# A change to a kernel

A Trainium2 kernel in raw Bass. Each change is traced through the code before it is run; then its result is given, and at the end why.

## The inputs

From the reference program:

~~~python
D_MODEL = 1024
BATCH = 1
SEQ = 512
DEPTH = 1
HG_HEADS = 4
HG_KDIM = 128
HG_VDIM = 128
HG_KWIDTH = HG_HEADS * HG_KDIM
HG_WIDTH = HG_HEADS * HG_VDIM
DA_HEADS = 4
DA_HEAD_DIM = 64
DA_WIDTH = DA_HEADS * 2 * DA_HEAD_DIM
MIX_WIDTH = HG_WIDTH + DA_WIDTH
IN_SIZES = (HG_KWIDTH, HG_KWIDTH, HG_WIDTH, HG_WIDTH, DA_WIDTH, DA_WIDTH, DA_WIDTH)
IN_WIDTH = sum(IN_SIZES)
D_FF = -(-8 * D_MODEL // (3 * 256)) * 256
CHUNK = 64
Q_BLOCK = 128
EPS = 1e-6
N_MOD = 6
HEAD_DIM = 64
NSA_HEADS = 8
NSA_KV_GROUPS = 2
NSA_REP = NSA_HEADS // NSA_KV_GROUPS
SB_HEADS = 8
CMP_BLOCK = 32
CMP_STRIDE = 16
CMP_HIDDEN = 2 * HEAD_DIM
SEL_BLOCK = 64
SEL_TOPK = 8
WINDOW = 512
SEL_Q_CHUNK = 64
D_FF_2 = -(-8 * D_MODEL // (3 * 256)) * 256
RMS_EPS = 1e-6
NEG_INF = -1e30
FORCE_PRIORITY = 1e4
ATTN_SCALE = 1.0 / math.sqrt(HEAD_DIM)
NSA_Q_DIM = NSA_HEADS * HEAD_DIM
NSA_KV_DIM = 6 * NSA_KV_GROUPS * HEAD_DIM
NSA_GATE_DIM = 3 * NSA_HEADS
SB_QKV_DIM = 3 * SB_HEADS * HEAD_DIM
def setup_inputs(seed=0):
    out = dict(first_inputs(seed))
    for name, value in second_inputs(seed + 1).items():
        if name != "x":
            out[name + "_2"] = value
    return out
def setup_inputs(seed=0):
    import zlib
    import numpy as np
    out = dict(_drawn_inputs(seed))
    spreads = {}
    factors = {'b_ada': 4.121,
     'norm1_w': 7.383,
     'hgrn_gnorm_w': 8.0,
     'diff_lambda_q1': 4.001,
     'diff_lambda_k1': 64.0,
     'diff_lambda_q2': 64.0,
     'diff_subln_w': 64.0,
     'norm2_w': 8.0,
     'cmp_pos_k_2': 200.0,
     'cmp_pos_v_2': 23.843,
     'diff_lambda_k2': 8.0}
    for name, (base, spread) in spreads.items():
        noise = np.random.default_rng([zlib.crc32(name.encode()), seed]).standard_normal(out[name].shape)
        drawn = base * np.exp(spread * noise) if base else spread * noise
        out[name] = __import__('jax').numpy.asarray(drawn.astype(out[name].dtype))
    for name, factor in factors.items():
        out[name] = (out[name] * factor).astype(out[name].dtype)
    return out
~~~

## The kernel

This version passes the check below. Parts that the changes do not touch are left out, as marked.

~~~python
import itertools
from contextlib import ExitStack
import concourse.bass as bass
from concourse import mybir
F32 = mybir.dt.float32
F32R = mybir.dt.float32r
I32 = mybir.dt.int32
ALU = mybir.AluOpType
ACT = mybir.ActivationFunctionType
AX_X = mybir.AxisListType.X
ds = bass.ds
P = 128
T = 512
NT = T // P
D = 1024
KT = D // P
F = 2816
FT = F // P
HEADS1 = 4
NSA_H, GROUPS, REP, HD = 8, 2, 4, 64
NCMP, CPAD, CSTRIDE, CBLOCK = 31, 32, 16, 32
EPS = 1e-6
BIG = -1.0e30
SCALE = HD ** -0.5
INV = 1.0 / SCALE
LAMBDA_INIT = 0.2
LEVELS = [64, 32, 16, 8, 4, 2, 1]
SPANS = [1, 2, 4, 8, 16, 32, 64]
HALF = T // 2
CHUNK_AT = [0, 1, 3, 2]
DOFF = {1: 0, 2: 512, 4: 768, 8: 896, 16: 960, 32: 992, 64: 1008, 128: 1016}
ZOFF = [0, 128, 384, 768]
ZLEN = [P * (i + 1) for i in range(NT)]
ZW = sum(ZLEN)
SQ_ROOT = D ** -0.5
CLAMP, SQ_SCALE, SQ_BACK, SQ_OVER = 2.0 ** 64, 2.0 ** -34, 2.0 ** 68, 2.0 ** 60
# ... lines 37 to 43 stand in the diff
def plan():
    order = [
        Phase("in1", 4, 2, 2, 0), Phase("a1", 7, 2, 2, 0), Phase("da1", 1, 6, 6, 0),
        Phase("out1a", 1, 8, 0, 3), Phase("out1", 1, 8, 0, 8), Phase("ff1", 22, 2, 1, 0), Phase("down1", 4, 6, 0, 2),
        Phase("kc2", 1, 2, 2, 0), Phase("qa2", 2, 2, 2, 0), Phase("kv2", 1, 5, 5, 0), Phase("b2", 6, 2, 2, 0),
        Phase("gate2", 4, 2, 2, 0), Phase("mergeA", 4, 2, 0, 2), Phase("mergeB", 4, 4, 2, 2),
        Phase("out2", 4, 2, 0, 2), Phase("ff2", 22, 2, 1, 0), Phase("down2", 4, 6, 0, 2),
    ]
    u, a, d = 0, 0, 2
    for ph in order:
        ph.u0, ph.a0, ph.d0 = u, a, d
        u, a, d = u + ph.iters * ph.units, a + ph.iters * ph.act, d + ph.iters * ph.dve
    return {ph.name: ph for ph in order}, u
def build(nc, t_in, out):
    PH, UNITS = plan()
    ctx = ExitStack()
    with ctx:
        base = 1280
        here = [base]
        def at(name, shape, dt=F32, where=None):
            n = 4
            for s in shape[1:]:
                n *= s
            off = here[0] if where is None else where
            if where is None:
                here[0] += (n + 31) // 32 * 32
            return nc.alloc_sbuf_tensor_at(name, shape, dt, offset=off)
        res = at("res", [P, KT, T])
        u_at = here[0]
        uh = at("uh", [P, KT, T], F32R)
        ul = at("ul", [P, KT, T], F32R)
        wraw = at("wraw", [P, 2, KT * P])
        wh = at("wh", [P, 2, KT * P], F32R)
        wl = at("wl", [P, 2, KT * P], F32R)
        a_at = here[0]
        ada = at("ada", [P, MSLOTS, D])
        scb = at("scb", [P, 2, D])
        ident = at("ident", [P, P])
        ones = at("ones", [P, P])
        vt1 = at("vt1", [P, P])
        vt2 = at("vt2", [P, P])
        mod1 = at("mod1", [P, 48])
# ... lines 86 to 98 left out
        ada0 = at("ada0", [P, FSLOTS, D], where=r_at + 28 * K2)
# ... lines 100 to 189 left out
        f_in = [sem(f"f_in{n}") for n in range(FRONT)]
        ada0_in, ada_in = [sem(f"ada0_in{n}") for n in range(FSLOTS)], [sem(f"ada_in{n}") for n in range(MSLOTS)]
        x_sq, x_add, x_sum, x_std, x_col = sem("x_sq"), sem("x_add"), sem("x_sum"), sem("x_std"), sem("x_col")
        x_rstd, xn_ok, gain0_ok, x_t = sem("x_rstd"), sem("xn_ok"), sem("gain0_ok"), sem("x_t")
        mod_done = sem("mod_done")
# ... lines 195 to 199 left out
        drain_a, drain_v = sem("drain_a"), sem("drain_v")
# ... lines 201 to 208 left out
        g_f, g_k, g_d, g_q = sem("g_f"), sem("g_k"), sem("g_d"), sem("g_q")
# ... lines 210 to 231 left out
        ADA = [t_in[n] for n in ("w_ada", "w_ada_2")]
        DOWN = [(0, 8), (8, 16), (16, 22)]
        def unit_source(name, i, c, snap):
# ... lines 235 to 237 left out
                return w[bass.ds(snap(n), 1), :, a * P:b * P].rearrange("o p x -> (o p) x"), b - a
            if name in TILES:
                return tile(W["w_in"], TILES[name][i * PH[name].units + c])
            if name in ("out1a", "out1"):
                half = 0 if name == "out1a" else NT
                return tile(W["w_out"], c, half, half + NT)
            if name == "out2":
                return tile(W["w_out_2"], i * 2 + c)
            if name in ("ff1", "ff2"):
                return tile(W[("w_ffn_gate", "w_ffn_up")[c] + ("" if name == "ff1" else "_2")], i)
            if name in ("down1", "down2"):
                return tile(W["w_ffn_down" if name == "down1" else "w_ffn_down_2"], i * 2 + c // 3, *DOWN[c % 3])
            if name == "qa2":
                return tile(W["w_in_2"], i * 2 + c)
            if name in ("kc2", "kv2"):
                return tile(W["w_in_2"], 4 + (c if name == "kc2" else KV_PARTS[c]))
            if name == "b2":
                return tile(W["w_in_2"], i * 2 + (11 + c))
            i0 = 4 if name == "mergeB" else 0
            if name != "mergeA" and c < 2:
                return tile(W["w_in_2"], i + (23 + 8 * c + i0))
            return tile(W[("w_proj_a_2", "w_proj_b_2")[c % 2]], i + i0, 0, 4)
        KV_PARTS = (6, 2, 4, 3, 5)
        NSA_TILES, ATT_TILES = 24, 36
        PARTS = ((0, 1), (2,), (3,))
        B2_UNITS, GATE_UNITS = 12, 8
        PORTIONS = [12] * ATT_TILES + [24] * 2
        FILL = {}
        for m_, n_ in enumerate(PORTIONS):
            done_ = sum(PORTIONS[:m_])
            FILL[m_] = (done_ // 24, done_ % 24, done_ % 24 + n_)
        def work(m):
            if m < NSA_TILES:
                return m // 6, (m // 3) % 2, PARTS[m % 3]
            return 4 + (m - NSA_TILES) // 3, None, PARTS[m % 3]
        def span_of(m):
            return 512 if m % 3 == 2 else 384
        def place(m, i):
            first = P if i == 1 else 0
            return slice(first, first + ZLEN[i])
        def closes(m):
            if not 0 <= m < ATT_TILES:
# ... lines 280 to 292 stand in the diff
            MOD_AFTER[PH["ff1"].u0 + 2 * n_ + 2] = [40 + 2 * n_, 41 + 2 * n_]
        for n_ in range(12):
            MOD_AFTER[PH["down1"].u0 + 2 * n_ + 2] = [84 + n_]
        TILES = {"in1": [4, 0, 5, 6, 7, 8, 1, 9], "a1": [2, 10, 3, 11, 16, 20, 12, 13, 14, 15, 24, 17, 21, 25],
                 "da1": [18, 22, 26, 19, 23, 27]}
        DRAINED = {}
        for name_ in TILES:
            for n_, tile_ in enumerate(TILES[name_]):
                DRAINED[tile_] = PH[name_].a0 + n_ + 1
        A1_UNITS, STEPS, SLOTS = len(TILES["a1"]), 8 * HEADS1, 4 * HEADS1 + 4
        SLOT_END = [KT + (A1_UNITS - 1) * KT * (p + 1) // SLOTS for p in range(SLOTS)]
        def done_in(n):
            return sum(end < KT * (n + 1) for end in SLOT_END) if n else -1
        DRAIN_AT = {done_in(n) + 1: n for n in range(A1_UNITS)}
        SPLIT_IN, SPLIT_AT = {}, {0: 1}
        for n_ in range(2, A1_UNITS):
            t_ = done_in(n_ - 1)
            early = 2 * KT * n_ <= (SLOT_END[t_ - 1] if t_ else KT) + SLOT_END[t_]
            (SPLIT_IN if early else SPLIT_AT)[t_ if early else t_ + 1] = n_
        STEP_OF = [(2 * (p // 16) + p % 2, (p % 16) // 2) for p in range(STEPS)]
        GROWN = [sum(1 if s_ == 0 else 2 for _, s_ in STEP_OF[:p + 1]) for p in range(STEPS)]
        MERGED = [p + 1 + sum(1 for _, s_ in STEP_OF[:p + 1] if s_ == 7) for p in range(STEPS)]
        LAST_STEP = [p for h_ in range(HEADS1) for p in range(STEPS) if STEP_OF[p] == (h_, 7)]
        PACKED = [sum(1 for _, s_ in STEP_OF[:p + 1] if s_ < 7) for p in range(STEPS)]
        TURN_V, TURN_K = {1: 0, 2: 1, 13: 2, 14: 3}, {8: 0, 10: 1, 16: 2, 18: 3}
        SUM_U, HEAD_O = {9: 0, 11: 1, 17: 2, 19: 3}, {11: 0, 12: 1, 18: 2, 20: 3}
# ... lines 319 to 330 stand in the diff
        OUT1_BANKS = [B[n] for n in (0, 2, 3, 1, 4, 5, 6, 7)]
        def spare(m):
            return B[2 + (m + 1) % 2]
        def da_fill(m):
            return DA_FILL.get(m)
        def over(eng, name, body, peel=False, part=None):
            a, b = part or (0, PH[name].iters)
            if peel and a == 0:
                body(0)
                a = 1
            if b == a + 1:
                body(a)
            elif b > a:
                with eng.Fori(a, b) as i:
                    body(i)
        def keys_of(h, m):
            rows = p1[:, 4 + h:6 + h, :].rearrange("p a t -> p (a t)")[:, 0:2 * (HALF + m)]
            halves = rows.rearrange("p (j r) -> p j r", j=2)[:, :, 0:HALF]
            return halves.rearrange("p j (n b i) -> p j n b i", b=2, i=m)[:, :, :, 0, :].rearrange("p j n i -> p n j i")
        def queries_of(h, m, c):
            rows = p1[:, h:h + 2, :].rearrange("p a t -> p (a t)")[:, c * P + m:c * P + m + 2 * (HALF - m)]
            halves = rows.rearrange("p (j r) -> p j r", j=2)[:, ::-1, 0:P]
            return halves.rearrange("p j (n b i) -> p j n b i", b=2, i=m)[:, :, :, 0, :].rearrange("p j n i -> p n j i")
        @block.sync
        def _(sp):
            def load_unit(ph, i, c):
                u = i * ph.units + (ph.u0 + c)
                slot = (ph.u0 + c) % 2
                src, nk = unit_source(ph.name, i, c, sp.snap)
# ... lines 360 to 366 stand in the diff
                t = j % 48
                sp.dma_start(ada[:, j % MSLOTS, :], ADA[j // 48][t * P:(t + 1) * P, :]).then_inc(ada_in[j % MSLOTS], 16)
            def load_mods_behind(u):
                for j in itertools.chain(MOD_AHEAD.get(u - 2, ()), MOD_STATES.get(u - 2, ()), MOD_AFTER.get(u - 2, ())):
                    if j + MSLOTS < 96:
                        load_mod(j + MSLOTS)
            def load_front_mod(q):
                k, tile = q // 2, q // 2 + (0 if q % 2 else KT)
                if q >= FSLOTS:
# ... lines 376 to 381 stand in the diff
            sp.dma_start(vt1[:], t_in["vec_1"]).then_inc(vec_in, 16)
            for j in range(NT):
                sp.dma_start(res[:, 2 * j:2 * j + 2, :],
                             t_in["x"].rearrange("(k p) t -> p k t", p=P)[:, 2 * j:2 * j + 2, :]).then_inc(x_in[j], 16)
            for k in range(KT):
                load_front_mod(2 * k)
                load_front_mod(2 * k + 1)
                if k < FRONT // 2:
                    load_front_unit(2 * k)
                    load_front_unit(2 * k + 1)
                if k == 1:
                    sp.dma_start(lamv[:].rearrange("p a d -> p (a d)"),
                                 t_in["lam"].broadcast_to([P, 4 * HD])).then_inc(lam_in, 16)
                if k == 4:
                    sp.dma_start(vt2[:], t_in["vec_2"]).then_inc(vec_in, 16)
            sp.dma_start(scb[:, 1, :], t_in["c_2"].broadcast_to([P, D])).then_inc(c_land, 16)
            def gemm(name, tail=None):
                ph = PH[name]
                def body(i):
                    for c in range(ph.units):
                        load_unit(ph, i, c)
                        if isinstance(i, int):
                            load_mods_behind(ph.u0 + i * ph.units + c)
                        if c == 1 and tail and isinstance(i, int) and i == 0:
                            tail()
                if name in ("ff1", "down1"):
                    for i in range(ph.iters):
# ... lines 409 to 419 stand in the diff
                load_mods_behind(ph.u0 + n)
            gemm("da1")
            gemm("out1a")
            def compress_weights():
                sp.wait_ge(n_rstd, 2)
                for n, (w1, w2) in enumerate((("cmp_w1_k_2", "cmp_w2_k_2"), ("cmp_w1_v_2", "cmp_w2_v_2"))):
                    sp.dma_start(w1c[:, n], t_in[w1][0].rearrange("(j p) h -> p j h", p=P)).then_inc(c_in, 16)
                    sp.dma_start(w2c[:, 2 * n, :], t_in[w2][0]).then_inc(c_in, 16)
            gemm("out1")
            gemm("ff1")
            gemm("down1")
            gemm("kc2")
            gemm("qa2", tail=compress_weights)
            gemm("kv2")
            gemm("b2")
            gemm("gate2")
            gemm("mergeA")
            gemm("mergeB")
            gemm("out2")
            gemm("ff2")
            gemm("down2")
            for j in (0, 1, 2, 3):
                sp.wait_ge(o_row[j], 2)
                sp.dma_start(out[0, j * P:(j + 1) * P, :], outb[:, j, :]).then_inc(stored, 16)
            sp.wait_ge(stored, 16 * NT)
        @block.gpsimd
        def _(g):
            n = [0]
            def step(ins, signal=const_ok):
                ins.then_inc(signal, 1)
                n[0] += 1
                g.wait_ge(signal, n[0])
            nc.gpsimd.iota(lmask[:, 7, :], [[1, P]], base=0, channel_multiplier=0).then_inc(g_iota, 1)
            nc.gpsimd.iota(lmask[:, 6, :], [[0, P]], base=0, channel_multiplier=1).then_inc(g_iota, 1)
            step(nc.gpsimd.memset(ident[:], 0.0))
            step(nc.gpsimd.affine_select(out=ident[:], in_=ident[:], compare_op=ALU.not_equal, fill=1.0, base=0,
                                         pattern=[[-1, P]], channel_multiplier=1))
            step(nc.gpsimd.memset(ones[:], 1.0))
            step(nc.gpsimd.memset(epst, EPS))
            step(nc.gpsimd.memset(eps2, EPS * EPS))
            def add_square(k, t):
                g.wait_ge(sq_ok, KT * (k - 1) + t + 1)
                if t == 1:
                    if k > 1:
                        g.wait_ge(n_sum, k - 1)
                    nc.gpsimd.tensor_tensor(ssq[:], sq[:, 0], sq[:, 1], ALU.add).then_inc(ssq_ok, 1)
                else:
                    g.wait_ge(ssq_ok, 6 * (k - 1) + t - 1)
                    nc.gpsimd.tensor_tensor(ssq[:], ssq[:], sq[:, t % 2], ALU.add).then_inc(ssq_ok, 1)
            def add_raw_square(t):
                g.wait_ge(sqr_ok, t + 1)
                if t == 1:
                    nc.gpsimd.tensor_tensor(ssr[:], sqr[:, 0], sqr[:, 1], ALU.add).then_inc(ssr_ok, 1)
                else:
                    g.wait_ge(ssr_ok, t - 1)
                    nc.gpsimd.tensor_tensor(ssr[:], ssr[:], sqr[:, t % 2], ALU.add).then_inc(ssr_ok, 1)
# ... lines 476 to 495 left out
            for n, pos in enumerate((POS_K, POS_V)):
# ... lines 497 to 500 left out
                for level, k in enumerate((8, 4, 2, 1)):
                    g.wait_ge(c_pos, 5 * n + level + 1)
                    dst = wpos[:, 0:k] if k > 1 else wfin[:, n:n + 1]
                    nc.gpsimd.tensor_tensor(dst, wpos[:, 0:k], wpos[:, k:2 * k], ALU.add).then_inc(c_pos, 1)
# ... lines 505 to 530 left out
        def _(pe):
# ... lines 532 to 650 left out
            for k in range(KT):
                mm = nc.tensor.transpose(B[k // NT][:, (k % NT) * P:(k % NT + 1) * P],
                                         vt1[:, C_COLS + k:C_COLS + k + 1].broadcast_to([P, P]), ident[:])
# ... lines 654 to 667 left out
            for q in (2, 3):
                pe.wait_ge(ada0_in[q], 16)
                for k in range(KT):
                    mm = nc.tensor.matmul(B[3][:, q - 2:q - 1], ada0[:, q, k * P:(k + 1) * P],
                                          vt1[:, C_COLS + k:C_COLS + k + 1], start=(q == 2 and k == 0),
# ... lines 673 to 682 left out
            for k in range(KT):
                begun = min(2 * k, FRONT)
                for n in range(begun, min(begun + 2, FRONT)):
# ... lines 686 to 691 left out
                for n in range(min(begun + 2, FRONT)):
                    front_tile(n, k)
            def a1_tiles(x0, x1):
                ph = PH["a1"]
# ... lines 696 to 708 left out
            def turn_values(h):
                pe.wait_ge(drain_a, max(FRONT, DRAINED[8 + h]))
# ... lines 711 to 717 left out
            def level_products(p):
# ... lines 719 to 721 left out
                if s_ == 0:
                    pe.wait_ge(drain_a, max(FRONT, DRAINED[h]))
# ... lines 724 to 789 left out
            def da_turn(m):
# ... lines 791 to 797 left out
                if m + 1 in HG_AT:
                    pe.wait_ge(mx_f, HG_AT[m + 1] + 1)
# ... lines 800 to 803 left out
            def da_output(m):
                h, part = divmod(m, 3)
                pe.wait_ge(wt_ok, m + 1)
                if part == 0:
# ... lines 808 to 810 left out
                    else:
                        pe.wait_ge(drain_a, PH["da1"].a0)
# ... lines 813 to 821 left out
            def da_spare(m):
# ... lines 823 to 829 left out
                if m in HG_AT:
                    pe.wait_ge(mx_n, HG_AT[m] + 1)
                    for n, c in enumerate(CHUNK_AT):
                        bank = spare(m)[:, n * P:(n + 1) * P]
                        mm = nc.tensor.transpose(bank if c < 2 else bank[:, ::-1],
                                                 p1[:, 8 + HG_AT[m], c * P:(c + 1) * P], ident[:])
                    mm.then_inc(mx_t, 1)
            def fill1(m, second):
# ... lines 838 to 840 left out
                if m0 == 0 and not second:
                    take(ph, 0, n)
                    if ph.name == "da1" or n == 0:
# ... lines 844 to 846 left out
                    if ph.name == "out1a" and n == 0:
                        pe.wait_ge(mx_l, HEADS1)
                slot, cut = (ph.u0 + n) % 2, m0 + (m1 - m0) // 3
                rh, rl = (uh, ul) if ph.name == "da1" else (mixh, mixl)
# ... lines 851 to 866 left out
            def out1_first(t):
                ph = PH["out1a"]
# ... lines 869 to 1103 left out
        def _(act):
# ... lines 1105 to 1160 left out
            A(vt1[:, C_COLS:C_COLS + KT], vt1[:, C_COLS:C_COLS + KT], ACT.Silu).then_inc(c_silu, 1)
# ... lines 1162 to 1168 left out
            for n in range(2):
                A(scb[:, 0, n * T:(n + 1) * T], B[n][:], ACT.Copy).then_inc(c_wide, 1)
# ... lines 1171 to 1173 left out
            for k in range(KT):
# ... lines 1175 to 1178 left out
                for n in (2 * k, 2 * k + 1):
                    if n < FRONT:
# ... lines 1181 to 1187 left out
                A(tn[:, k % 4], xn[:, k, :], ACT.Identity, bias=mod1[:, k:k + 1],
# ... lines 1189 to 1194 left out
            def a1_drain(n):
                ph = PH["a1"]
                act.wait_ge(unit_done, ph.u0 + n + 1 + U1)
                tile, bank = TILES["a1"][n], B[(ph.u0 + n) % 2]
# ... lines 1199 to 1202 left out
            def a1_rounded(n):
                u = PH["a1"].u0 + n
                act.wait_ge(w_in[u % 2], 16 * (u // 2 + 1 - FRONT // 2))
# ... lines 1206 to 1220 left out
            for t in range(SLOTS + 1):
                if t in DRAIN_AT:
# ... lines 1223 to 1226 left out
                    if TILES["a1"][n] == 15:
# ... lines 1228 to 1267 left out
            for m in range(DA_TILES_N + 3):
                if m - 1 in HG_AT:
                    h = HG_AT[m - 1]
# ... lines 1271 to 1286 left out
                if m in DA_ENDED and DA_FILL[m][0] is PH["da1"]:
                    n = DA_FILL[m][1]
                    act.wait_ge(unit_done, PH["da1"].u0 + n + 1 + U1)
                    A(p1[:, TILES["da1"][n], :], B[1][:], ACT.Copy).then_inc(drain_a, 1)
# ... lines 1291 to 1307 left out
            norm_u(1, mod1[:, 24:32])
            act.wait_ge(c_land, 16)
            A(scb[:, 1, :], scb[:, 1, :], ACT.Silu).then_inc(c_silu, 1)
# ... lines 1311 to 1432 left out
                        act.wait_ge(unit_done, ph.u0 + 4 * (i - 4) + c + 1 + U1)
                        act.wait_ge(y_f, i + Y1)
                        A(ms[:, c], B[c][:], ACT.Sigmoid).then_inc(drain_a, 1)
                act.wait_ge(y_f, i + (Y1 + 1))
                A(yh[:, i, :], yf[:, 0], ACT.Copy).then_inc(y_h, 1)
            nc.scalar.preload_act_table(ACT.Sqrt)
            residual_squares("out2", 3)
            norm_std(3)
            norm_u(3, mod2[:, 24:32])
            ffn("ff2", FT)
            nc.scalar.preload_act_table(ACT.Sqrt)
            final_squares(4)
            norm_std(4)
            act.wait_ge(n_col, 4)
            act.wait_ge(o_c, KT - 1)
            act.wait_ge(o_t, KT)
            for j in (1, 3):
                A(outb[:, j, 0:D - P], outb[:, j, 0:D - P], ACT.Copy, scale=rcol[:, j:j + 1]).then_inc(o_row[j], 1)
                A(outb[:, j, D - P:D], B[5 + j % 2][:, j * P:(j + 1) * P], ACT.Copy, scale=rcol[:, j:j + 1]).then_inc(o_row[j], 1)
        @block.vector
        def _(v):
            V = nc.vector
            seq = [0]
            def split(u, slot, landed=None, nk=KT):
                v.wait_ge(w_in[slot], 16 * (u // 2 + 1 - FRONT // 2) if landed is None else landed)
                if isinstance(u, int) and u < FRONT + 2:
                    v.wait_ge(unit_done, u - FRONT + 1 + U1)
                else:
                    v.wait_ge(unit_done, u - 1 + U1)
                n = nk * P
                V.tensor_copy(wh[:, slot, 0:n], wraw[:, slot, 0:n]).then_inc(w_hi, 1)
                v.wait_ge(w_hi, u + 1)
                V.tensor_tensor(wl[:, slot, 0:n], wraw[:, slot, 0:n], wh[:, slot, 0:n].bitcast(F32),
                                ALU.subtract).then_inc(w_split, 1)
                if isinstance(u, int):
                    for j in MOD_AFTER.get(u, ()):
                        modulation(j)
            def ahead(ph, i, c, nk=KT):
                uc = ph.u0 + c + 1
                landed = None if isinstance(i, int) else i * (8 * ph.units) + 16 * (uc // 2 + 1 - FRONT // 2)
                split(i * ph.units + uc, uc % 2, landed, nk)
# ... lines 1474 to 1480 stand in the diff
                V.tensor_tensor_reduce(ada[:, slot, :], ada[:, slot, :], scb[:, m, :], 1.0, vt[:, t:t + 1],
                                       ALU.mult, ALU.add, modt[:, t:t + 1]).then_inc(mod_done, 1)
            def front_modulation(q):
                t, slot = q // 2 + (0 if q % 2 else KT), q % FSLOTS
# ... lines 1485 to 1490 stand in the diff
                               else (fraw[n - 2][:], fh[n - 2][:], fl[n - 2][:]))
                V.tensor_tensor(lo, raw, hi.bitcast(F32), ALU.subtract).then_inc(w_split, 1)
            def loop(ph, body, part=None):
                a, b = part or (0, ph.iters)
                with v.Fori(a, b) as i:
                    body(i)
            def plain(name, part=None, begun=False):
                ph = PH[name]
                def body(i):
                    for c in range(ph.units):
                        ahead(ph, i, c)
                if begun:
                    for c in range(1, ph.units):
                        ahead(ph, 0, c)
                    part = (1, ph.iters)
                loop(ph, body, part)
            def add_residual(name, gates, skip_last=False):
                ph = PH[name]
                per = ph.units // 2
                def body(i, last=False):
                    for t in range(2):
                        for c in range(per):
                            if not (last and t == 1 and c == per - 1):
                                ahead(ph, i, t * per + c)
                        v.wait_ge(unit_done, i * ph.units + (ph.u0 + (t + 1) * per) + U1)
                        if isinstance(i, int):
                            r, gcol = res[:, 2 * i + t, :], gates[:, 2 * i + t:2 * i + t + 1]
                        else:
                            r = res[:, ds(i * 2 + t, 1), :].rearrange("p a t -> p (a t)")
                            gcol = gates[:, ds(i * 2 + t, 1)]
                        V.scalar_tensor_tensor(r, B[t][:], gcol, r, op0=ALU.mult, op1=ALU.add).then_inc(drain_v, 1)
                if name == "down1":
                    v.wait_ge(mod_done, 48)
                    for i in range(ph.iters):
                        body(i)
                elif not skip_last:
                    loop(ph, body)
                else:
                    with v.Fori(0, ph.iters - 1) as i:
                        body(i)
                    body(ph.iters - 1, last=True)
# ... lines 1532 to 1534 left out
            def norm_u(nu, shift):
                v.wait_ge(gain_ok, nu)
                v.wait_ge(n_rstd, nu)
                for t in range(KT + 1):
# ... lines 1539 to 1543 left out
                    if t:
                        s = t - 1
                        v.wait_ge(n_uh, KT * nu + s + 1)
                        V.scalar_tensor_tensor(ul[:, s, :], tn[:, s % 4], shift[:, s:s + 1],
                                               uh[:, s, :].bitcast(F32), op0=ALU.add,
                                               op1=ALU.subtract).then_inc(n_ul, 1)
            def gains(nu, modt, vt, norm_row, sc_col):
                V.scalar_tensor_tensor(gain[:, nu, :], modt[:, sc_col:sc_col + 8], 1.0,
                                       vt[:, norm_row:norm_row + 8], op0=ALU.add, op1=ALU.mult).then_inc(gain_ok, 1)
# ... lines 1553 to 1597 left out
            def add_x_square(k):
                v.wait_ge(x_sq, k + 1)
                if k == 1:
                    V.tensor_tensor(ssq[:], sqf[:, 0, :], sqf[:, 1, :], ALU.add).then_inc(x_add, 1)
                else:
                    v.wait_ge(x_add, k - 1)
                    V.tensor_tensor(ssq[:], ssq[:], sqf[:, k % 4, :], ALU.add).then_inc(x_add, 1)
# ... lines 1605 to 1608 left out
            def front_columns(k):
                v.wait_ge(c_col, 1)
                for n, t in enumerate((KT + k, k)):
                    V.tensor_tensor(mod1[:, t:t + 1], B[3][:, n:n + 1], vt1[:, t:t + 1], ALU.add).then_inc(mod_done, 1)
                front_factor(k)
            def front_factor(k):
                v.wait_ge(mod_done, 2 * k + 2)
                V.scalar_tensor_tensor(gain[:, 0, k:k + 1], mod1[:, KT + k:KT + k + 1], 1.0,
                                       vt1[:, NORM_A + k:NORM_A + k + 1], op0=ALU.add, op1=ALU.mult).then_inc(gain0_ok, 1)
# ... lines 1618 to 1625 left out
            v.wait_ge(vec_in, 16)
            v.wait_ge(c_wide, 2)
            front_modulation(0)
            v.wait_ge(x_std, 1)
            V.reciprocal(rcol, std).then_inc(x_col, 1)
            front_modulation(1)
            front_factor(0)
            v.wait_ge(x_rstd, 1)
            x_normed(0)
            front_rest(0)
            front_low(0)
            front_rest(1)
            x_normed(1)
            front_columns(1)
            for k in range(1, KT):
                if k < FRONT // 2:
                    front_rest(2 * k)
                    front_rest(2 * k + 1)
                    front_low(k)
                for n in (2 * k, 2 * k + 1):
                    if n < KT:
                        x_normed(n)
                if k + 1 < KT:
                    front_gain(k + 1)
                if k >= FRONT // 2:
                    front_low(k)
                if k == 3:
                    l0, l1 = vt1[:, LB:LB + 4], vt1[:, LB + 4:LB + 8]
                    link(V.tensor_tensor(lsc[:, 0:4], l0, l1, ALU.max))
                    link(V.tensor_tensor(lsc[:, 4:8], l0, lsc[:, 0:4], ALU.subtract))
                    link(V.tensor_tensor(lsc[:, 8:12], l1, lsc[:, 0:4], ALU.subtract))
                    v.wait_ge(lam_in, 16)
                    for m in range(2):
                        link(V.tensor_tensor_reduce(lamv[:, 2 * m, :], lamv[:, 2 * m, :], lamv[:, 2 * m + 1, :], 1.0, 0.0,
                                                    ALU.mult, ALU.add, lsc[:, 20 + m:21 + m]))
                if k == 6:
                    v.wait_ge(setup_a, 1)
                    link(V.tensor_tensor(lsc[:, 12:16], lsc[:, 4:8], lsc[:, 8:12], ALU.add))
                    link(V.reciprocal(lsc[:, 16:20], lsc[:, 12:16]))
                    link(V.tensor_tensor(lbs, lsc[:, 4:8], lsc[:, 16:20], ALU.mult))
                    link(V.tensor_scalar(oml, lbs, -1.0, 1.0, ALU.mult, ALU.add))
# ... lines 1667 to 1672 stand in the diff
                    modulation(j)
                if n + 1 < A1_UNITS:
                    v.wait_ge(unit_done, u - 1 + U1)
                    v.wait_ge(w_hi, u + 1)
                    V.tensor_tensor(wl[:, u % 2, :], wraw[:, u % 2, :], wh[:, u % 2, :].bitcast(F32),
                                    ALU.subtract).then_inc(w_split, 1)
                    for j in MOD_AFTER.get(u, ()):
                        modulation(j)
                else:
                    split(u, u % 2)
            def forget(h):
                fk, f = p1[:, 4 + h, :], fd[:, h, 0:T]
                v.wait_ge(drain_a, DRAINED[4 + h])
                V.tensor_scalar(f, fk, oml[:, h:h + 1], lbs[:, h:h + 1], ALU.mult, ALU.add).then_inc(g_f, 1)
                v.wait_ge(g_f, h + 1)
                V.tensor_scalar(fk, f, -1.0, 1.0, ALU.mult, ALU.add).then_inc(g_k, 1)
            def span_products(p, ms):
                for m in ms:
                    for h in (2 * p, 2 * p + 1):
                        if m > 1:
                            v.wait_ge(g_d, 14 * p + 2 * SPANS.index(m) - 1 + h % 2)
                        sp_ = fd[:, h, DOFF[m]:DOFF[m] + T // m].rearrange("p (n a) -> p n a", a=2)
                        V.tensor_tensor(fd[:, h, DOFF[2 * m]:DOFF[2 * m] + T // (2 * m)], sp_[:, :, 0], sp_[:, :, 1],
                                        ALU.mult).then_inc(g_d, 1)
            def grow(p):
                h, s_ = STEP_OF[p]
                v.wait_ge(g_p, p + 1)
                if s_ == 0:
                    V.tensor_tensor(p1[:, h, :], p1[:, h, :], fd[:, h, 0:T], ALU.mult).then_inc(g_q, 1)
                    return
                m = SPANS[s_ - 1]
                n, d = HALF // m, DOFF[m]
                late = p1[:, h, m:T - m].rearrange("p (j g i) -> p j g i", j=2, i=m)[:, :, 0:n - 1:2, :]
                soon = fd[:, h, d:d + 2 * n + 2].rearrange("p (j g) -> p j g", j=2)[:, :, 0:n:2]
                V.tensor_tensor(late, late, soon.unsqueeze(3).broadcast_to([P, 2, n // 2, m]), ALU.mult).then_inc(g_q, 1)
                rows = p1[:, 4 + h:6 + h, :].rearrange("p a t -> p (a t)")[:, 0:T + 2 * m]
                soon = rows.rearrange("p (j g i) -> p j g i", j=2, i=m)[:, :, 0:n:2, :]
                late = fd[:, h, d + 1:d + 2 * n - 1].rearrange("p (j g) -> p j g", j=2)[:, :, 0:n - 1:2]
                V.tensor_tensor(soon, soon, late.unsqueeze(3).broadcast_to([P, 2, n // 2, m]), ALU.mult).then_inc(g_q, 1)
            def merge(p):
                h, s_ = STEP_OF[p]
# ... lines 1714 to 1729 left out
            def states(h):
# ... lines 1731 to 1735 left out
                for c in (1, 2):
                    v.wait_ge(g_s, 3 * h + c)
                    V.scalar_tensor_tensor(st[:, h % 2, c, :], st[:, h % 2, c - 1, :],
                                           fd[:, h, DOFF[P] + CHUNK_AT[c]:DOFF[P] + CHUNK_AT[c] + 1], B[3][:, c * P:(c + 1) * P],
                                           op0=ALU.mult, op1=ALU.add).then_inc(g_s, 1)
            forget(0)
            split(PH["a1"].u0, 0)
            split(PH["a1"].u0 + 1, 1)
# ... lines 1744 to 1767 left out
            for j in MOD_STATES[PH["da1"].u0 + 1]:
                modulation(j)
            def da_biased(m):
# ... lines 1771 to 1774 left out
                for ab in range(2):
                    for i in parts:
                        c = 2 * i + ab
                        mm = V.tensor_tensor_reduce(z1[2 * (m % 3) + ab][:, place(m, i)],
                                                    B[4 + 2 * (m % 2) + ab][:, place(m, i)],
                                                    dm1[:, 384 - P * i:T], 1.0, -3.0e38, ALU.add, ALU.max,
# ... lines 1781 to 1795 left out
            def da_weights(m):
# ... lines 1797 to 1806 left out
                for i in parts:
                    pp = place(m, i)
                    mm = V.scalar_tensor_tensor(b[:, pp], a[:, pp], rcs[:, 2 * i:2 * i + 1], b[:, pp],
                                                op0=ALU.mult, op1=ALU.add)
# ... lines 1811 to 1825 left out
            def head_normed(h):
                o = p1[:, 8 + h, :] if h < HEADS1 else p1[:, 20 + h, :]
                V.tensor_tensor(o.rearrange("p (c d) -> p c d", c=NT), o.rearrange("p (c d) -> p c d", c=NT),
                                rsh[:, 4 * h:4 * h + 4].unsqueeze(2).broadcast_to([P, NT, P]),
                                ALU.mult).then_inc(mx_n, 1)
            def hg_gated(h, bank):
                v.wait_ge(mx_t, h + 1)
                v.wait_ge(drain_a, DRAINED[15])
                V.scalar_tensor_tensor(p1[:, 12 + h, :], bank[:], vt1[:, GNORM:GNORM + 1], p1[:, 12 + h, :],
                                       op0=ALU.mult, op1=ALU.mult).then_inc(mx_f, 1)
            def da_scaled(h):
                v.wait_ge(mx_t, HEADS1 + h + 1)
                V.tensor_scalar(p1[:, 16 + h, :], (B[2], B[3], B[0], B[2])[h][:], vt1[:, SUBLN:SUBLN + 1],
                                1.0 - LAMBDA_INIT, ALU.mult, ALU.mult).then_inc(mx_f, 1)
            def mix_rest(h):
                v.wait_ge(mx_h, h + 1)
                V.tensor_tensor(mixl[:, h, :], p1[:, 12 + h, :], mixh[:, h, :].bitcast(F32),
                                ALU.subtract).then_inc(mx_l, 1)
            def add_out1(ph, t, bank):
                v.wait_ge(unit_done, ph.u0 + t + 1 + U1)
                V.scalar_tensor_tensor(res[:, t, :], bank[:], mod1[:, 16 + t:17 + t], res[:, t, :],
                                       op0=ALU.mult, op1=ALU.add).then_inc(drain_v, 1)
            def split_out1(name, t):
                u = PH[name].u0 + t
                split(u, u % 2, None, NT)
            v.wait_ge(const_ok, 5 + 2)
            v.wait_ge(g_a, MERGED[STEPS - 1])
            hg, da = slice(0, 16), slice(16, 32)
            for m in range(DA_TILES_N + 3):
                if m - 1 in DA_ENDED and DA_FILL[m - 1][0] is PH["out1a"]:
                    if DA_FILL[m - 1][1] == 0:
                        v.wait_ge(mod_done, 24)
                    add_out1(PH["out1a"], DA_FILL[m - 1][1], B[1])
                if m < DA_TILES_N:
                    if m % 3 == 0:
                        if m:
                            v.wait_ge(zb_ok, 2 * m)
                        next_table(dm1, 0.25)
                    da_biased(m)
                if m == 1:
                    guard_sums(hg, 0)
                if m >= 5 and m % 3 == 2:
                    clamp(m // 3 - 1)
                if 1 <= m <= DA_TILES_N:
# ... lines 1870 to 1877 stand in the diff
                    hg_gated(HG_AT[m], spare(m))
                if m in DA_BEGUN:
                    ph, n = DA_FILL[m][0:2]
                    if ph is PH["da1"] and n < 5:
                        split(ph.u0 + n + 1, (ph.u0 + n + 1) % 2)
                    else:
                        split_out1("out1a", 0 if ph is PH["da1"] else n + 1)
            split_out1("out1a", 4)
            guard_sums(da, 3)
            split_out1("out1a", 5)
            root_sums(da, 3)
            for h in range(HEADS1):
                head_normed(HEADS1 + h)
            split_out1("out1a", 6)
            da_scaled(0)
            da_scaled(1)
            mix_rest(HEADS1)
            split_out1("out1a", 7)
            da_scaled(2)
            mix_rest(HEADS1 + 1)
            da_scaled(3)
            mix_rest(HEADS1 + 2)
            split_out1("out1", 0)
            mix_rest(HEADS1 + 3)
            wf = vt1[:, NORM_F:NORM_F + KT]
            V.tensor_tensor(wfs[:], wf, wf, ALU.mult).then_inc(wf_ok, 1)
            v.wait_ge(wf_ok, 1)
            V.tensor_scalar(wfs[:], wfs[:], 1.0 / D, EPS / D, ALU.mult, ALU.add).then_inc(wf_ok, 1)
            for t in range(KT):
                if t + 1 < KT:
                    split_out1("out1", t + 1)
                else:
                    split(PH["ff1"].u0, PH["ff1"].u0 % 2)
                add_out1(PH["out1"], t, OUT1_BANKS[t])
                if t == 5:
                    v.wait_ge(mod_done, 40)
                    gains(1, mod1, vt1, NORM_B, 32)
            split(PH["ff1"].u0 + 1, (PH["ff1"].u0 + 1) % 2)
            norm_rstd(1)
            norm_u(1, mod1[:, 24:32])
            ffn("ff1", 0)
            v.wait_ge(mod_done, 64)
            v.wait_ge(wf_ok, 3)
            V.scalar_tensor_tensor(gain[:, 2, :], mod2[:, 8:16], 1.0, vt2[:, NORM_A:NORM_A + KT],
                                   op0=ALU.add, op1=ALU.mult).then_inc(wf_ok, 1)
            v.wait_ge(wf_ok, 4)
            V.tensor_tensor(gain[:, 2, :], gain[:, 2, :], wf, ALU.mult).then_inc(gain_ok, 1)
            add_residual("down1", mod1[:, 40:48])
# ... lines 1926 to 1943 left out
            for n in range(2):
# ... lines 1945 to 1947 left out
                V.tensor_scalar(hx[:, n], B[4 + n][:, 0:GROUPS * NCMP], hb[:, n:n + 1], None,
                                ALU.add).then_inc(c_hx, 1)
# ... lines 1950 to 1958 left out
            for b in range(2):
                ins = V.tensor_tensor(zc[:, :, b:NSA_H:2, :],
                                      B[6 + b][:].rearrange("p (i h n) -> p i h n", i=NT, h=REP),
                                      bc[:, :, b:NSA_H:2, :], ALU.add)
# ... lines 1963 to 1974 left out
            clink(V.tensor_reduce(csm, z3, AX_X, ALU.add))
# ... lines 1976 to 2002 left out
            def pair_biased(m):
# ... lines 2004 to 2007 left out
                for ab in range(2):
                    if m >= 3:
                        v.wait_ge(a_t, 2 * (m - 3) + ab + 1)
                    for i in parts:
                        c = 2 * i + ab
                        mm = V.tensor_tensor_reduce(zt[2 * (m % 3) + ab][:, place(m, i)],
                                                    B[4 + 2 * (m % 2) + ab][:, place(m, i)],
                                                    (dm3 if ab else dm2)[:, 384 - P * i:T], 1.0, -3.0e38,
                                                    ALU.add, ALU.max, mxs[:, c:c + 1])
# ... lines 2017 to 2033 left out
            def pair_masked(m):
                parts = work(m)[2]
                v.wait_ge(a_z, m + 1)
                for ab in range(2):
                    for i in parts:
                        zd = B[4 + 2 * (m % 2) + ab][:, place(m, i).stop - P:place(m, i).stop]
                        mm = V.tensor_tensor(zd, zd, nst[:], ALU.add)
# ... lines 2041 to 2082 left out
            for i in range(KT):
# ... lines 2084 to 2097 left out
                V.tensor_tensor(yf[:, 0], ms[:, 0], ms[:, 1], ALU.add).then_inc(y_f, 1)
# ... lines 2099 to 2128 left out
def kernel(**inputs):
# ... lines 2130 to 2163 left out
    for name, a in laid.items():
        a = _np.ascontiguousarray(a)
        arrays[f"in_{name}_dram"] = a
        t_in[name] = nc.dram_tensor(f"in_{name}_dram", a.shape, _mybir.dt.from_np(a.dtype), kind="ExternalInput").ap()
# ... lines 2168 to 2171 left out
~~~

## The check

Each version is built for the chip and then run in the instruction-level simulator with its race detector on. The run must end, and the outputs must be finite and agree with the reference within bounds. A version can fail by a data race, a semaphore race, a deadlock, NaN or inf, wrong values, a read of memory that it has not written, or a refusal by the build. The simulator fills memory that was never written with NaN and refuses most reads of bytes that still belong to an earlier tile. The race detector takes semaphore waits and drains, with what follows from them, as order. Queue order serves between TensorE's matmuls and transposes, except in the row-tile case below; on another engine it does not order a compute instruction's write after an earlier compute instruction's read, whatever the distance. It also counts as data races, when nothing orders them, two engines on one PSUM bank and 32-partition quadrant, reads included; two matmuls from different row tiles of one tiling mode into one bank and quadrant; and two Pool instructions in which different Q7 cores both read or both write the same 16 partitions, the cores being counted from each operand's start partition. A wait on an engine's compute instruction covers its earlier compute instructions. Most reads of SBUF or PSUM bytes last written under another tensor's name are refused, padding included.

## Change 1, to the kernel above

~~~diff
--- before.py
+++ after.py
@@ -37,7 +37,7 @@
 B_ADA, NORM_A, NORM_B, NORM_F, LB, GNORM, SUBLN = 0, 48, 56, 64, 72, 80, 81
 C_COLS, POS_K, POS_V = 88, 72, 88
 U1, H1, Y1 = 0, 1, 1
-FRONT, FSLOTS, MSLOTS = 8, 8, 4
+FRONT, FSLOTS, MSLOTS, MOD0 = 8, 8, 4, 20
 class Phase:
     def __init__(self, name, iters, units, act, dve):
         self.name, self.iters, self.units, self.act, self.dve = name, iters, units, act, dve
@@ -280,13 +280,11 @@
                 return None
             pair, br, _ = work(m)
             return pair if m % 3 == 2 and br != 0 else None
-        MOD_AFTER = {PH["a1"].u0 + n + 1: [15 + n] for n in range(1, 13)}
-        MOD_AHEAD = {PH["da1"].u0: [28]}
-        MOD_STATES = {PH["da1"].u0 + 1: [29, 30]}
+        MOD_AFTER = {PH["a1"].u0 + n + 1: [MOD0 - 1 + n] for n in range(1, 13)}
+        MOD_AHEAD = {PH["da1"].u0: [32]}
+        MOD_STATES = {PH["da1"].u0 + 1: [33, 34]}
         for n_ in range(2):
-            MOD_AFTER[PH["da1"].u0 + 2 * n_ + 1] = [31 + n_]
-        for n_ in range(4):
-            MOD_AFTER[PH["out1a"].u0 + n_] = [33 + n_]
+            MOD_AFTER[PH["da1"].u0 + 2 * n_ + 1] = [35 + n_]
         for n_ in range(3):
             MOD_AFTER[PH["out1"].u0 + n_ + 1] = [37 + n_]
         for n_ in range(22):
@@ -319,12 +317,12 @@
         VALUES_TURNED, KEYS_TURNED = (1, 2, 5, 6), (3, 4, 7, 8)
         DA_TILES_N = 3 * HEADS1
         V_AT = {3 * h + 2: h for h in range(HEADS1)}
-        HG_AT = {4: 0, 6: 1, 7: 2, 9: 3}
+        HG_AT = {3: 0, 4: 1, 6: 2, 7: 3}
         DA_FILL = {}
         for m_, (name_, n_, a_, b_) in enumerate(
                 [("da1", n, a, a + 12) for n in range(3) for a in (0, 12)] + [("da1", 3, 0, 24), ("da1", 4, 0, 24)]
-                + [("da1", 5, 0, 12), ("da1", 5, 12, 24), ("out1a", 0, 0, 12), ("out1a", 1, 0, 12),
-                   ("out1a", 2, 0, 6), ("out1a", 2, 6, 12)]):
+                + [("da1", 5, 0, 12), ("da1", 5, 12, 24), ("out1a", 0, 0, 12), ("out1a", 1, 0, 6),
+                   ("out1a", 1, 6, 12), ("out1a", 2, 0, 12)]):
             DA_FILL[m_] = (PH[name_], n_, a_, b_, 3 * (KT if name_ == "da1" else NT))
         DA_BEGUN = [m_ for m_ in DA_FILL if DA_FILL[m_][2] == 0]
         DA_ENDED = [m_ for m_ in DA_FILL if DA_FILL[m_][3] == DA_FILL[m_][4]]
@@ -360,7 +358,7 @@
                 sp.wait_ge(w_split, u - 1)
                 sp.dma_start(wraw[:, slot, 0:nk * P], src).then_inc(w_in[slot], 16)
             def load_mod(j):
-                if j < 16 + MSLOTS:
+                if j < MOD0 + MSLOTS:
                     sp.wait_ge(unit_done, FRONT + U1)
                 else:
                     sp.wait_ge(mod_done, j - MSLOTS + 1)
@@ -376,6 +374,9 @@
                     sp.wait_ge(mod_done, q - FSLOTS + 1)
                 src = t_in["w_ada_cols"][q - 2] if q in (2, 3) else ADA[0][tile * P:(tile + 1) * P, :]
                 sp.dma_start(ada0[:, q % FSLOTS, :], src).then_inc(ada0_in[q % FSLOTS], 16)
+            def load_late_mod(j):
+                sp.wait_ge(mod_done, j - FSLOTS + 1)
+                sp.dma_start(ada0[:, j % FSLOTS, :], ADA[0][j * P:(j + 1) * P, :]).then_inc(ada0_in[j % FSLOTS], 16)
             def load_front_unit(n):
                 src, nk = unit_source("in1", n // 2, n % 2, sp.snap)
                 sp.dma_start(wraw[:, n, :] if n < 2 else fraw[n - 2][:], src).then_inc(f_in[n], 16)
@@ -409,11 +410,13 @@
                         body(i)
                 else:
                     over(sp, name, body, peel=bool(tail))
+            for j in range(16, MOD0):
+                load_late_mod(j)
             ph = PH["a1"]
             load_unit(ph, 0, 0)
             load_unit(ph, 0, 1)
             load_unit(ph, 1, 0)
-            for j in range(16, 16 + MSLOTS):
+            for j in range(MOD0, MOD0 + MSLOTS):
                 load_mod(j)
             for n in range(3, len(TILES["a1"])):
                 load_unit(ph, n // 2, n % 2)
@@ -1474,7 +1477,7 @@
             def modulation(j):
                 m, t, slot = j // 48, j % 48, j % MSLOTS
                 modt, vt = (mod1, vt1) if m == 0 else (mod2, vt2)
-                v.wait_ge(ada_in[slot], 16 * ((j - 16) // MSLOTS + 1))
+                v.wait_ge(ada_in[slot], 16 * ((j - MOD0) // MSLOTS + 1))
                 if j == 48:
                     v.wait_ge(c_silu, 2)
                     v.wait_ge(vec_in, 32)
@@ -1485,6 +1488,11 @@
                 v.wait_ge(ada0_in[slot], 16 * (q // FSLOTS + 1))
                 V.tensor_tensor_reduce(ada0[:, slot, :], ada0[:, slot, :], scb[:, 0, :], 1.0, vt1[:, t:t + 1],
                                        ALU.mult, ALU.add, mod1[:, t:t + 1]).then_inc(mod_done, 1)
+            def late_modulation(j):
+                slot = j % FSLOTS
+                v.wait_ge(ada0_in[slot], 16 * (j // FSLOTS + 1))
+                V.tensor_tensor_reduce(ada0[:, slot, :], ada0[:, slot, :], scb[:, 0, :], 1.0, vt1[:, j:j + 1],
+                                       ALU.mult, ALU.add, mod1[:, j:j + 1]).then_inc(mod_done, 1)
             def front_rest(n):
                 v.wait_ge(w_hi, n + 1)
                 raw, hi, lo = ((wraw[:, n, :], wh[:, n, :], wl[:, n, :]) if n < 2
@@ -1667,6 +1675,9 @@
                     link(V.tensor_tensor(lsc[:, 22:23], lsc[:, 20:21], lsc[:, 21:22], ALU.subtract))
                     link(V.tensor_scalar(nlam, lsc[:, 22:23], LAMBDA_INIT, -1.0, ALU.add, ALU.mult))
             level_masks(range(5, 7))
+            for j in range(16, MOD0):
+                late_modulation(j)
+            v.wait_ge(mod_done, MOD0)
             def split_next(n):
                 u = PH["a1"].u0 + n + 1
                 for j in MOD_AHEAD.get(u, ()):
@@ -1870,8 +1881,8 @@
                     da_weights(m - 1)
                 if m == 2:
                     root_sums(hg, 0)
-                if 3 <= m <= 6:
-                    head_normed(m - 3)
+                if 2 <= m <= 5:
+                    head_normed(m - 2)
                 if m - 1 in HG_AT:
                     mix_rest(HG_AT[m - 1])
                 if m in HG_AT:
~~~

### Trace

1. The diff, in order.
   - Constants: adds `MOD0 = 20`.
   - Schedule: `MOD_AFTER`, `MOD_AHEAD` and `MOD_STATES` move four columns on, and out1a's four modulations go.
   - `HG_AT` moves to 3, 4, 6, 7 (banks B[2], B[3]; `mx_n`, `mx_t`, `mx_f`, `mx_h`, `mx_l`).
   - `DA_FILL` 11 to 13: out1a unit 1 is now halved and unit 2 whole (bank B[1]).
   - `load_mod` threshold, and the new `load_late_mod` into `ada0` slots 0 to 3.
   - SP order: late loads go before the a1 loads, and the `ada` prefill becomes 20..23.
   - `modulation` count base; new `late_modulation` plus `wait_ge(mod_done, MOD0)`.
   - `head_normed` runs at m = 2..5.

2. Late load against the earlier use of its slot. For j=16 SP waits `mod_done` >= 9. Vector issues modulations 0 and 1, then the two columns for 2 and 3, then 4 onward, one increment each, so 9 means q=8, the last user of slot 0. For j=19 the value is 12, which means q=11 in slot 3. A wait on an engine's compute instruction covers its earlier compute instructions. The PE reads of slots 2 and 3 (q=2,3) precede the reloads q=10,11. No overwrite of live data.

3. Does `ada0_in` count right? Slot 0 receives q=0, q=8 and j=16: 16, 32, 48. `late_modulation` waits `16 * (16 // 8 + 1)` = 48, and the same for 17 to 19. Could the third load satisfy the wait for 32? It is issued only after modulation 8 has completed, which is past that wait. One DMA is in flight per semaphore, so partial DMA counts do not mix.

4. The new operands: an SBUF tile, `scb[:, 0, :]`, the scalar `vt1[:, j:j+1]` and output `mod1[:, j:j+1]`, in the same form as `front_modulation`. `scb[:, 0]` is written by ACT under `c_wide` and waited for at the head of the vector section. The `c_2` load touches only `scb[:, 1]`. Columns 16..19 of `vt1` are b_ada, under `vec_in`. Legal and written.

5. `ada0` sits at `r_at + 28 * K2`, over other buffers, and now lives longer. Which ones? The map is in left-out lines. The first printed vector work afterwards is `forget(0)`, writing `fd[:, h, 0:T]`. `fd` needs 1020 words or so per head (`DOFF[128]` = 1016, plus 4) for four heads, about 16 KiB, the size of slots 0..3. `v.wait_ge(mod_done, MOD0)` stands before it, so late reads and their in-place writes have completed. An ACT or Pool writer of those four slots cannot be checked from the print. This stays an unseen risk.

6. Can SP block? Late loads need `mod_done` 12, produced inside the front loop from front loads already issued. The a1 loads follow. Vector meets a1 splits only after the late modulations. No cycle.

7. `ada` ring: prefill 20..23 into slots 0..3, under `unit_done` >= FRONT. a1.u0 = 8, so the keys are 10..21 for modulations 20..31, loading 24..35. Key 22: 32, loading 36. Key 23: 33, 34, then 35, loading 37, 38, 39. Key 25: 36, loading 40. out1.u0 = 36: keys 37, 38, 39 for 37, 38, 39, loading 41, 42, 43. ff1 keys begin at 46 with 40, 41. The sequence has no gap or repeat.

8. Ring waits. Load 24 waits `mod_done` >= 21, which is modulation 20. `modulation(24)` waits `16 * ((24 - 20) // 4 + 1)` = 32, and slot 0 has had 20 and 24. Middle: modulation 36 waits 80 on slot 0, after loads 20, 24, 28, 32, 36. Last: j=95 gives 16 * 19 = 304, and slot 3 holds 23, 27, ..., 95, nineteen loads. Agreement.

9. SP at u=25 waits for `mod_done` 34, 35, 36. Modulations 33 and 34 are in the states block. 35 follows `split(23)`, whose data and whose weight 24 are loaded already. At u=27 load 40 needs 37, after `split(25)`, also loaded. Progress continues. With out1a's modulations gone, consumers still hold: `mod_done` is 37 before the wait for 24, and 40 is reached by `split` of unit 39, before t == 5.

10. `head_normed(0)` now directly follows `root_sums(hg, 0)`. Is `rsh` waited for? Vector queue order is no read-after-write guarantee, as the Trainium skill's "VectorE: DVE Perf Modes" states. `head_normed` has no wait in its printed body. In the tail, `root_sums(da, 3)` is likewise followed at once by `head_normed(HEADS1 + h)` in the verified version, so the same function there must already leave its result ordered. The hg call has the same form; its body is left out.

11. Heads against turns: normed at 2, 3, 4, 5; transposed at 3, 4, 6, 7, with `mx_n` 1, 2, 3, 4. Each is ready one or two rounds earlier. Vector in round 3 runs `da_weights(2)`, `head_normed(1)`, then `hg_gated(0, B[2])` on `mx_t` 1; PE needs only `mx_n` 1 for that. Then `da_turn(2)` waits `mx_f` 1 before taking the same bank, as `m + 1 in HG_AT` is derived from the table.

12. Spare banks: m=3 B[2], 4 B[3], 6 B[3], 7 B[2]. `V_AT` is 2, 5, 8, 11, so no round holds both jobs. At m=3, B[2] was last used by the weight turn of tile 0. The wait for its drain is not decided here. Round 4 pairs `mix_rest(0)` with `hg_gated(1)`, which is the consecutive case the old 6, 7 had. ACT's rounding follows `m - 1 in HG_AT`, rounds 4, 5, 7, 8. Whether `mixh` is free that early depends on the unseen map.

13. `DA_FILL`: out1a 0 at 10; 1 at 11 (0..6) and 12 (6..12); 2 at 13 (0..12). Each sums to 12. Fill 10 needs `mx_l` 4; `mix_rest(3)` is at round 8, earlier than before. The adds from B[1] come at 11, 13, 14.

14. Splits: `DA_BEGUN` gives unit 1 at 10, unit 2 at 11, unit 3 at 13. `split(31)` waits `unit_done` 30, meaning unit 29 (n=1), finished in fill 12. PE's n=2 at 13 needs the split made at 11 and the add at the head of vector round 13, which waits only for fill 12. The bank wait for n>0 is in left-out lines, inside the `m0 == 0` branch. No cycle appears.

15. Weighing: every printed count closes. The riskiest new access is the late DMA into `ada0` slots 0..3 and its reads, against `fd`; `v.wait_ge(mod_done, MOD0)` closes it on the vector side. Remaining doubt is a hidden alias with another engine's writer, and the earlier bank use at m=3. Either would show as a data race. The forecast is a pass.

Verdict before the run: it passes the check (chance of passing: 81 in 100).

### Result

The version passed the check. It also gave the right result on a Trainium2 chip.

## Why change 1 passed

A near version failed with a data race:

~~~text
RaceCondition: Single-core race (core 0)
WRITE(fd_94) without proper synchronization with prior op WRITE(ada0_70) which is DVE instruction #111, but this WRITE is only synchronized with DVE instructions through #110.
Prior Instruction I-7636 : DVE TENSOR_TENSOR_REDUCE wait:S[ada0_in0]>=48 out=[dt.float32@ada0_70_set:[[8192, 128], [1, 1024]], dt.float32@mod1_61_set+16:[[48, 128], [1, 1]]] in=[dt.float32@ada0_70_set:[[8192, 128], [1, 1024]], dt.float32@scb_56_set:[[2048, 128], [1, 1024]], dt.float32@vt1_59_set+16:[[128, 128], [1, 1]], 1] isa_opcode=174 verify=True op_name=TENSOR_TENSOR_REDUCE rd1_en=True subdim=0 shape=CustomDveShape.TTSS imm2=0.0 row=1 perf_max=0 stateful=False 
[cut]
~~~

From that version to this one:

~~~diff
--- before.py
+++ after.py
@@ -1678,4 +1678,5 @@
             for j in range(16, MOD0):
                 late_modulation(j)
+            v.wait_ge(mod_done, MOD0)
             def split_next(n):
                 u = PH["a1"].u0 + n + 1
~~~

The weakest place is the storage under `ada0`. `late_modulation` writes its product back into `ada0[:, slot, :]`, and the message shows that these bytes also serve `fd`. Soon afterwards `forget(0)` writes `fd[:, h, 0:T]`.

The near version lacked only `v.wait_ge(mod_done, MOD0)`. Its message names a write of `fd_94` after DVE instruction #111. That instruction waits `S[ada0_in0]>=48` and writes `mod1_61_set+16`, so it is `late_modulation(16)` in slot 0. The later write was ordered only through #110. The message does not print the later instruction; it is likely the one in `forget(0)`.

The deciding rule is the check's: waits and drains, with what follows from them, make order. Queue order on the vector engine does not. The Trainium skill's "VectorE: DVE Perf Modes" also says that its pipeline flush does not make a same-engine read-after-write safe. It does not measure this write-after-write pair.

With the line, `mod_done` reaches 20 only after sixteen front and four late increments, so all four in-place writes are complete. In the kernel before the change, the front modulations used the same slots. `front_factor` begins with a wait of `2 * k + 2`, which is 16 at k = 7 and likely protected them there.

The trace in hindsight. Step 5 decided the case: it matched `fd` to slots 0..3 by size and named `v.wait_ge(mod_done, MOD0)` as the line before `forget(0)`. The message confirms the overlap that the trace could only suspect. Recounting agrees: 48 for the third load of slot 0, 9 and 12 for the late loads of 16 and 19, 304 for modulation 95, and fills 10 to 13.

Steps 5, 10, 12 and 14 leaned on left-out lines: other writers over `ada0`, the body of `root_sums`, the last use of B[2] and the room for `mixh`, and the bank wait in `fill1`. The pass settles these for the checker; the chip run shows a right result only.

To carry over. When a change keeps a buffer in use longer and its address overlaps a later one, find the wait that covers the last in-place write before the first write of the new tenant, even when both are on the vector queue.
